# A change to a kernel

A Trainium2 kernel in raw Bass. Each change is traced through the code before it is run; then its result is given, and at the end why.

## The inputs

From the reference program:

~~~python
D_MODEL = 1024
BATCH = 1
SEQ = 512
DEPTH = 2
N_HEADS = 4
HEAD_DIM = D_MODEL // N_HEADS
BLOCK = 128
D_FF = 2816
N_EXPERTS = 8
TOP_K = 2
D_FF_EXPERT = D_FF // 4
PLE_DIM = 256
N_A = DEPTH // 2
N_B = DEPTH - N_A
N_DENSE = (DEPTH + 1) // 2
N_MOE = DEPTH // 2
DEEPNORM_ALPHA = (2.0 * DEPTH) ** 0.25
DEEPNORM_BETA = (8.0 * DEPTH) ** -0.25
FORGET_BIAS_INIT = 2.0
LN_EPS = 1e-5
kernel_name = "yoco_stickbreak_fox_moe_deepnorm"
_drawn_inputs = setup_inputs
def setup_inputs(seed: int = 0) -> dict:
    key = jax.random.key(seed)
    ks = jax.random.split(key, 20)
    d = D_MODEL
    f32 = jnp.float32
    sd = d ** -0.5
    beta = DEEPNORM_BETA
    nrm = lambda k, shape: jax.random.normal(k, shape, f32)
    x = nrm(ks[0], (BATCH, SEQ, d))
    p = nrm(ks[1], (DEPTH, BATCH, SEQ, PLE_DIM))
    qkv_col_scale = jnp.concatenate([jnp.ones((2 * d,), f32), jnp.full((d,), beta, f32)])
    a_w_qkv = nrm(ks[2], (N_A, d, 3 * d)) * sd * qkv_col_scale
    a_w_o = nrm(ks[3], (N_A, d, d)) * sd * beta
    kvf_col_scale = jnp.concatenate([jnp.ones((d,), f32), jnp.full((d,), beta, f32),
                                     jnp.ones((N_HEADS,), f32)])
    kvf_w = nrm(ks[4], (d, 2 * d + N_HEADS)) * sd * kvf_col_scale
    kvf_b_f = FORGET_BIAS_INIT + 0.1 * nrm(ks[5], (N_HEADS,))
    b_w_q = nrm(ks[6], (N_B, d, d)) * sd
    b_w_o = nrm(ks[7], (N_B, d, d)) * sd * beta
    ffn_w_gu = nrm(ks[8], (N_DENSE, d, 2 * D_FF)) * sd
    ffn_w_down = nrm(ks[9], (N_DENSE, D_FF, d)) * (D_FF ** -0.5) * beta
    moe_w_router = nrm(ks[10], (N_MOE, d, N_EXPERTS)) * sd
    moe_w_gu = nrm(ks[11], (N_MOE, N_EXPERTS, d, 2 * D_FF_EXPERT)) * sd
    moe_w_down = nrm(ks[12], (N_MOE, N_EXPERTS, D_FF_EXPERT, d)) * (D_FF_EXPERT ** -0.5) * beta
    ple_w_proj = nrm(ks[13], (DEPTH, PLE_DIM, d)) * (PLE_DIM ** -0.5) * beta
    ple_w_gate = nrm(ks[14], (DEPTH, d, d)) * sd
    ln_g = 1.0 + 0.02 * nrm(ks[15], (DEPTH, 2, d))
    ln_b = 0.02 * nrm(ks[16], (DEPTH, 2, d))
    return {"x": x, "p": p, "a_w_qkv": a_w_qkv, "a_w_o": a_w_o,
            "kvf_w": kvf_w, "kvf_b_f": kvf_b_f, "b_w_q": b_w_q, "b_w_o": b_w_o,
            "ffn_w_gu": ffn_w_gu, "ffn_w_down": ffn_w_down,
            "moe_w_router": moe_w_router, "moe_w_gu": moe_w_gu, "moe_w_down": moe_w_down,
            "ple_w_proj": ple_w_proj, "ple_w_gate": ple_w_gate,
            "ln_g": ln_g, "ln_b": ln_b}
def setup_inputs(seed=0):
    import zlib
    import numpy as np
    out = dict(_drawn_inputs(seed))
    spreads = {}
    factors = {'kvf_b_f': 64.0}
    for name, (base, spread) in spreads.items():
        noise = np.random.default_rng([zlib.crc32(name.encode()), seed]).standard_normal(out[name].shape)
        drawn = base * np.exp(spread * noise) if base else spread * noise
        out[name] = jnp.asarray(drawn.astype(out[name].dtype))
    for name, factor in factors.items():
        out[name] = (out[name] * factor).astype(out[name].dtype)
    return out
~~~

## The kernel

This version passes the check below. Parts that the changes do not touch are left out, as marked.

~~~python
from contextlib import ExitStack
import concourse.bass as bass
from concourse import mybir
F32 = mybir.dt.float32
R32 = mybir.dt.float32r
U32 = mybir.dt.uint32
I32 = mybir.dt.int32
ACT = mybir.ActivationFunctionType
ALU = mybir.AluOpType
AX = mybir.AxisListType
P = 128
SEQ = 512
D = 1024
KD = D // P
TT = SEQ // P
H = 4
DH = D // H
# ... lines 18 to 20 left out
NE = 8
FE = 704
# ... lines 23 to 30 left out
SCALE = 1.0 / float(DH) ** 0.5
# ... lines 32 to 36 left out
DEEP = 4
# ... lines 38 to 41 left out
PHASES = [
    ("q0", 8, KD * P), ("k0", 8, KD * P), ("v0", 8, 4 * 256), ("o0", 8, KD * P),
    ("ple0", 4, KP * P), ("gu", 2 * KF, KD * P), ("down", 16, KF // 2 * P), ("proj0", 4, KP * P), ("gate0", 8, KD * P),
    ("q1", 8, KD * P), ("k1", 8, KD * P), ("v1", 8, 4 * 256), ("o1", 8, KD * P),
# ... lines 46 to 68 left out
    return nc.Fori(0, NE, engines=[eng.engine], hint_back_edge=True)
# ... lines 70 to 93 left out
for _name in ("q0", "k0", "v0", "o0", "gu", "down", "proj0", "gate0", "q1", "k1", "v1", "o1", "proj1", "turn", "gate1"):
# ... lines 95 to 97 left out
for _name in ("q0", "k0", "gu", "q1", "k1"):
    OUT_HI[_name] = _n
    _n += COUNT[_name]
EARLY = ("q0", "o0", "gu", "gate0", "q1", "o1")
VALUES = ("v0", "v1")
LAG = {"q0": 3, "gu": 0, "gate0": 0, "q1": 4}
# ... lines 104 to 127 left out
def build(nc, x, p, a_w_qkv, a_w_o, kvf_w, kvf_b_f, b_w_q, b_w_o, ffn_w_gu, ffn_w_down,
          moe_w_router, moe_w_gu, moe_w_down, ple_w_proj, ple_w_gate, ln_g, ln_b, out):
    with ExitStack() as ctx:
        base = (nc.sbuf_base + 63) // 64 * 64
        place = [base]
        def at(name, shape, dt, offset):
            return nc.alloc_sbuf_tensor_at(name, shape, dt, offset=offset)
        def sb(name, shape, dt=F32):
            n = 4
            for s in shape[1:]:
                n *= s
            t = at(name, shape, dt, place[0])
            place[0] += (n + 31) // 32 * 32
            return t
# ... lines 142 to 159 left out
        clip_b = sb("clip_b", [P, P])
        ln_rows = sb("ln_rows", [64, P])
        ln_cols = sb("ln_cols", [P, 64])
        w_f = sb("w_f", [P, KD, H])
        w_r = sb("w_r", [P, KD, NE])
        b_f = sb("b_f", [P, H])
        zb = at("zb", [P, TRI], F32, place[0])
        ln_a = at("ln_a", [P, TRI], F32, place[0])
        sp_wide = at("sp_wide", [P, SEQ], F32, place[0] + 4 * TRI)
        y_mem = place[0]
        p_tok = sb("p_tok", [P, TT, PD])
        f_row = at("f_row", [H, SEQ], F32, place[0])
        h_tmp = [sb(f"h_tmp{i}", [P, SEQ]) for i in range(2)]
        y_sum = h_tmp[0]
        proj_raw = [raw[3][:, 0:512], raw[3][:, 512:1024], raw[3][:, 1024:1536], h_tmp[1][:, :]]
        eps = sb("eps", [P, 1])
        settled = sb("settled", [P, 1])
        head_rows = sb("head_rows", [P, H])
        f_abs = sb("f_abs", [P, TT, H])
        f_pre = sb("f_pre", [P, TT, H])
        neg_max = sb("neg_max", [P, TT])
# ... lines 181 to 189 stand in the diff
        g_diff = sb("g_diff", [P, TT])
        g_exp = sb("g_exp", [P, TT])
        g_sum = sb("g_sum", [P, TT])
        g_one = sb("g_one", [P, TT])
        g_two = sb("g_two", [P, TT])
        lanes = sb("lanes", [P, NE])
        lane_slots = sb("lane_slots", [P, NE])
        slot_f = sb("slot_f", [P, 2, TT])
        slot_i = sb("slot_i", [P, 2, TT], I32)
        part_i = [sb(f"part_i{i}", [P, 2, TT], I32) for i in range(2)]
        tiles_f = [sb(f"tiles_f{i}", [P, NE + 1]) for i in range(2)]
        tiles_i = sb("tiles_i", [P, NE + 1], I32)
        place_f = sb("place_f", [P, 2, TT])
        place_i = sb("place_i", [P, SLOT_TILES], I32)
        token_i = sb("token_i", [P, SLOT_TILES], I32)
        G = (place[0] + 63) // 64 * 64
        KB = 1024
        assert G + 96 * KB <= nc.sbuf_usable_end, (G, nc.sbuf_usable_end)
        x_tok = at("x_tok", [P, TT, D], F32, G)
        neg_incl_f = at("neg_incl_f", [P, P], F32, G + 90 * KB)
        q_hi = at("q_hi", [P, KD, SEQ], R32, G)
        q_lo = at("q_lo", [P, KD, SEQ], R32, G + 16 * KB)
        k_hi = at("k_hi", [P, KD, SEQ], R32, G + 32 * KB)
        k_lo = at("k_lo", [P, KD, SEQ], R32, G + 48 * KB)
# ... lines 214 to 219 left out
        xn_hi = at("xn_hi", [P, KD, SEQ], R32, G + 68 * KB)
        xn_lo = at("xn_lo", [P, KD, SEQ], R32, G + 32 * KB)
        ws_hi = at("ws_hi", [P, KD * P], R32, G + 52 * KB)
        ws_lo = at("ws_lo", [P, KD * P], R32, G + 56 * KB)
        e_hi = at("e_hi", [P, 4 * 256], R32, work0)
        e_lo = at("e_lo", [P, 4 * 256], R32, work0 + 16 * KB)
        proj_first = at("proj_first", [P, 4, SEQ], F32, work0 + 24 * KB)
        def embed_split(name, j):
            if name == "ple0":
                c = slice(CH - 512 + j // 2 * 256, CH - 256 + j // 2 * 256)
                return w_hi[j % 2][:, c], w_lo[j % 2][:, c]
            c = slice(j * 256, (j + 1) * 256)
            return e_hi[:, c], e_lo[:, c]
        pt_hi = [at(f"pt_hi{l}", [P, KP, SEQ], R32, G + (88, 48)[l] * KB) for l in range(2)]
        pt_lo = [at(f"pt_lo{l}", [P, KP, SEQ], R32, G + (92, 44)[l] * KB) for l in range(2)]
        sq = [at(f"sq{k}", [P, SEQ], F32, G + (52 + 2 * k) * KB) for k in range(KD)]
        rstd = at("rstd", [P, SEQ], F32, G + 84 * KB)
        he = at("he", [P, TT, KE * P], F32, G + 16 * KB)
        het_hi = at("het_hi", [P, KE, SEQ], R32, G + 28 * KB)
        het_lo = at("het_lo", [P, KE, SEQ], R32, G + 40 * KB)
        xg = at("xg", [P, TT, D], F32, G + 52 * KB)
# ... lines 241 to 246 stand in the diff
        place_d = at("place_d", [P, 2, TT], F32, G + 92 * KB + 576)
        gather_i = at("gather_i", [P, TT], I32, G + 92 * KB + 608)
        store_i = at("store_i", [P, TT], I32, G + 92 * KB + 640)
        lane_hot = at("lane_hot", [P, 2, TT, P], F32, G + 16 * KB)
        tile_hot = at("tile_hot", [P, 2, TT, SLOT_TILES], F32, G + 20 * KB)
        lane_ids = at("lane_ids", [P, P], F32, G + 42 * KB)
        tile_ids = at("tile_ids", [P, SLOT_TILES], F32, G + 43 * KB)
        spare = at("spare", [P, 1], F32, G + 43 * KB + 256)
        proj_hi = [at(f"proj_hi{j}", [P, 512], R32, G + (32, 36, 40, 22)[j] * KB) for j in range(RAW)]
        proj_lo = [at(f"proj_lo{j}", [P, 512], R32, G + (34, 38, 30, 25)[j] * KB) for j in range(RAW)]
        logits_e = at("logits_e", [NE, SEQ], F32, G + 94 * KB)
        place_c = at("place_c", [P, SLOT_TILES], F32, G + 93 * KB + 256)
        past = [at(f"past{i}", [P, SLOT_TILES], F32, G + 93 * KB + 512 + 256 * i) for i in range(2)]
        w_hi += [at(f"w_hi{i}", [P, CH], R32, G + (68 + 12 * (i - SPLIT)) * KB) for i in range(SPLIT, DEEP)]
        w_lo += [at(f"w_lo{i}", [P, CH], R32, G + (74 + 12 * (i - SPLIT)) * KB) for i in range(SPLIT, DEEP)]
        y_part = at("y_part", [P, 4, SEQ], F32, G + 40 * KB)
        y_rest = y_part[0:HALF, :, 2 * P:SEQ]
        g_row = at("g_row", [P, D], F32, G + 52 * KB)
        b_row = at("b_row", [P, D], F32, G + 56 * KB)
        y_one = at("y_one", [P, TT, D], F32, G + 16 * KB)
# ... lines 267 to 298 left out
        small_loaded = sem("small_loaded")
# ... lines 300 to 311 left out
        consts = sem("consts")
# ... lines 313 to 367 left out
        router_scaled = sem("router_scaled")
# ... lines 369 to 436 left out
        def _(sp_eng):
# ... lines 438 to 447 left out
            for part in range(4):
                f = slice(part * 256, (part + 1) * 256)
                sp_eng.dma_start(x_tok[:, :, f], xr[:, :, f]).then_inc(x_loaded[part], 16)
                if part < 2:
                    load_q(0, 0, part, False)
# ... lines 453 to 470 left out
            def load_small():
                sp_eng.dma_start(w_f[:, :, :], cols(kvf_w, 2 * D, H)).then_inc(small_loaded, 16)
                sp_eng.dma_start(w_r[:, :, :], cols(moe_w_router[0], 0, NE)).then_inc(small_loaded, 16)
                sp_eng.dma_start(b_f[:, :], kvf_b_f.rearrange("(a h) -> a h", a=1).to_broadcast([P, H])).then_inc(small_loaded, 16)
# ... lines 475 to 485 left out
            quads(sp_eng, "k0", from_cols(a_w_qkv[0], D))
# ... lines 487 to 494 left out
            quads(sp_eng, "q1", from_cols(b_w_q[0], 0))
            quads(sp_eng, "k1", from_cols(kvf_w, 0))
            quads(sp_eng, "v1", v_step(kvf_w, D))
            quads(sp_eng, "o1", from_cols(b_w_o[0], 0))
# ... lines 499 to 512 left out
            with experts(nc, sp_eng) as e:
                for c in range(6):
                    k0, nk, col = c % 3 * 3, (3, 3, 2)[c % 3], c // 3 * FE
                    if c == 4:
                        sp_eng.wait_ge(xg_loaded, 16 * TT)
                    src = moe_w_gu[0][bass.ds(e, 1), k0 * P:(k0 + nk) * P, col:col + FW]
# ... lines 519 to 529 left out
                for c in range(4):
                    full, r0, col = (3, 2)[c // 2], c // 2 * 3 * P, c % 2 * 512
                    raw_free(e, 8 + c)
                    src = moe_w_down[0][bass.ds(e, 1), r0:r0 + full * P, col:col + 512]
# ... lines 534 to 536 left out
                    if c >= 2:
                        src = moe_w_down[0][bass.ds(e, 1), (KE - 1) * P:FE, col:col + 512]
# ... lines 539 to 552 left out
            for row, w in ((g_row, ln_g), (b_row, ln_b)):
                sp_eng.dma_start(row[:, :], w.rearrange("l w d -> (l w) d")[3:4, :].to_broadcast([P, D])).then_inc(rows_loaded, 16)
# ... lines 555 to 573 left out
        def _(pool):
# ... lines 575 to 586 left out
            for t, op, fill, mult, step in cuts:
                pool.affine_select(out=t[:, :], in_=t[:, :], pattern=[[step, P]], compare_op=op, fill=fill,
                                   base=0, channel_multiplier=mult).then_inc(built, 1)
# ... lines 590 to 618 left out
            def store_rows(e, indexed_to):
                def store(n):
                    pool.wait_ge(banks_out, 8 * e + 16)
                    if n == 2:
                        y = y_tok[1][0:HALF, :].rearrange("p (k n) -> p k n", n=2 * P)
                        pool.tensor_tensor(y, y, y_rest, ALU.add).then_inc(y_added, 1)
# ... lines 625 to 649 left out
        def _(pe):
# ... lines 651 to 663 left out
            def tiles(name, m_hi, m_lo, ahead=0, slots=SPLIT, arriving=None, between={}, mixed_before=None):
                def step(q, i, j, last):
# ... lines 666 to 700 left out
                    if isinstance(i, int) and 4 * i + j in between:
                        between[4 * i + j]()
# ... lines 703 to 716 left out
            def mean(n):
                name = ("o0", "down", "o1")[n]
# ... lines 719 to 749 left out
            def embed_rows(j, part=range(TT)):
# ... lines 751 to 757 left out
                for t in part:
# ... lines 759 to 762 left out
                if part[-1] == TT - 1:
# ... lines 764 to 779 left out
            tiles("q0", x_hi, x_lo, arriving=0, between={3: turn_ln})
            tiles("k0", x_hi, x_lo, ahead=1)
            def scores_a(h):
                for g, n in enumerate(reversed(range(TT))):
                    if h:
                        pe.wait_ge(a_ready, TT * (h - 1) + g + 1)
                    else:
                        pe.wait_ge(drained, DRAINED["k0"] + 4 + g + 1)
                        pe.wait_ge(masks, 1)
                    for d in range(DT):
                        f = DT * h + d
                        mm3(bank[g][:, 0:WID[n]], k_hi[:, f, n * P:(n + 1) * P], k_lo[:, f, n * P:(n + 1) * P],
                            q_hi[:, f, n * P:], q_lo[:, f, n * P:], d == 0, False)
# ... lines 793 to 830 left out
            tiles("o0", q_hi, q_lo, mixed_before=0, between={6: lambda: turn_p(0)})
# ... lines 832 to 860 left out
            tiles("q1", x_hi, x_lo, arriving=2 * KD, ahead=1)
            pe.wait_ge(small_loaded, 48)
# ... lines 863 to 878 left out
            tiles("k1", x_hi, x_lo, ahead=1, between={0: turn_f, 3: add_gates})
            def scores_b(h):
                pe.wait_ge(sides_ready, h + 1)
                for m in range(TT):
# ... lines 883 to 886 left out
                    for d in range(DT):
                        f = DT * h + d
                        mm3(bank[m][:, 0:WB[m]], q_hi[:, f, m * P:(m + 1) * P], q_lo[:, f, m * P:(m + 1) * P],
                            k_hi[:, f, 0:WB[m]], k_lo[:, f, 0:WB[m]], d == 0, False)
# ... lines 891 to 920 left out
            tiles("o1", q_hi, q_lo, mixed_before=KD, between={6: lambda: turn_p(1)})
# ... lines 922 to 924 left out
            pe.wait_ge(router_scaled, 3)
            pe.matmul(bank[6][:, TT * NE:(TT + 1) * NE], ones[:, :], b_part[:, :], start=True, stop=True).then_inc(bias_done, 1)
            for k in range(KD):
                pe.wait_ge(centred, 2 * KD + k + 1)
                pe.matmul(bank[7][0:NE, :], w_r[:, k, :], x_exact[:, k, :], start=k == 0, stop=k == KD - 1).then_inc(routed, 1)
# ... lines 930 to 947 left out
            for m in range(TT):
                mm = pe.matmul(bank[7][:, (m + 1) * NE:(TT + 1) * NE].rearrange("p (t e) -> p t e", e=NE), ones[:, :],
                               sel_any[:, m:m + 1, :].to_broadcast([P, TT - m, NE]), start=False, stop=m == TT - 1,
# ... lines 951 to 991 left out
            def x_columns(o, t, n, kk, c, w):
                m_hi, m_lo = w_hi[c % DEEP][:, w], w_lo[c % DEEP][:, w]
# ... lines 994 to 1094 left out
            with nc.body("pe_expert_close", valid_engines=pe_only):
                nc.regs_alu(turn, turn, 1, op=ALU.add)
# ... lines 1097 to 1137 left out
        def _(act):
# ... lines 1139 to 1164 left out
            def deep_ahead(q, i, j):
                if 4 * i + j + DEEP - 1 < COUNT["gate1"]:
                    c = 4 * q + j + DEEP - 1
                    act.wait_ge(raw_loaded[c % RAW], 16 * (c // RAW + 1))
                    act.wait_ge(chunk_done, c + 1 - DEEP)
                    act.copy(w_hi[c % DEEP][:, 0:SIZE["gate1"]], raw[c % RAW][:, 0:SIZE["gate1"]]).then_inc(hi_ready, 1)
            def tiles_hi(name, dst, scale=1.0, between={}):
                def step(q, i, j, last):
# ... lines 1173 to 1175 left out
                    if isinstance(i, int) and 4 * i + j in between:
                        between[4 * i + j]()
# ... lines 1178 to 1196 left out
            def residual_hi(name, n):
                def step(q, i, j, last):
# ... lines 1199 to 1211 left out
                    if name == "o1" and last:
# ... lines 1213 to 1219 left out
            def affine_tile(n, k):
                g, b = ln_cols[:, n * KD + k:n * KD + k + 1], ln_cols[:, 32 + n * KD + k:33 + n * KD + k]
# ... lines 1222 to 1227 left out
            def shift_exact(k):
                act.activation(x_exact[:, k, :], x_exact[:, k, :], ACT.Identity,
                               bias=ln_cols[:, 32 + k:33 + k]).then_inc(affine, 1)
# ... lines 1231 to 1235 left out
            def norm(n):
# ... lines 1237 to 1251 left out
                act.wait_ge(consts, CONSTS)
# ... lines 1253 to 1264 left out
            def gate(layer, n):
                name = f"gate{layer}"
                def step(q, i, j, last):
# ... lines 1268 to 1272 left out
                    if last:
                        second_early("q1")
# ... lines 1275 to 1284 left out
            tiles_hi("q0", q_hi, SCALE)
            tiles_hi("k0", k_hi)
            def mix_high(l, h):
                act.wait_ge(mixed, KD * l + DT * (h + 1))
                for d in range(DT):
                    act.copy(q_hi[:, DT * h + d, :], bank[6 + d][:, :]).then_inc(mix_hi, 1)
# ... lines 1291 to 1339 left out
            tiles_hi("q1", q_hi, SCALE)
# ... lines 1341 to 1348 left out
            tiles_hi("k1", k_hi, between={1: gate_logs})
# ... lines 1350 to 1369 left out
            second_early("o1")
            mix_high(1, H - 1)
            residual_hi("o1", 2)
# ... lines 1373 to 1417 left out
            def deep_hi(e, c):
                e, c = (e, c) if c < 12 else (e + 1, c - 12)
                j, s = c % DEEP, ring[c % SLOTS]
                act.wait_ge(raw_loaded[c % SLOTS], 16 * slot_loads(e, c))
                act.wait_ge(chunk_done, L0 + 12 * e + c + 1 - DEEP)
# ... lines 1423 to 1434 left out
            def until_turned(e, count_e):
                def body(n):
                    for c in range(10):
                        deep_hi(e, c + DEEP - 1)
# ... lines 1439 to 1467 left out
            def second_product(e, count_e):
                def body(n):
                    for c in range(2, 4):
                        deep_hi(e, 8 + c + DEEP - 1)
# ... lines 1472 to 1550 left out
        def _(dve):
# ... lines 1552 to 1573 left out
            def deep_ahead(q, i, j):
                if 4 * i + j + DEEP - 1 < COUNT["gate1"]:
                    c, n = 4 * q + j + DEEP - 1, SIZE["gate1"]
                    dve.wait_ge(hi_ready, c + 1)
                    minus(w_lo[c % DEEP][:, 0:n], raw[c % RAW][:, 0:n], w_hi[c % DEEP][:, 0:n].bitcast(F32)
                          ).then_inc(lo_ready, 1)
            def low(dst, psum, hi, scale=1.0):
                return dve.scalar_tensor_tensor(out=dst, in0=psum, scalar=scale, in1=hi.bitcast(F32),
                                                op0=ALU.mult, op1=ALU.subtract)
            def tiles_lo(name, hi, lo, scale=1.0, between={}):
                def step(q, i, j, last):
                    ahead(name, q, j, last)
                    dve.wait_ge(out_hi, OUT_HI[name] + 4 * i + j + 1)
                    low(lo[:, 4 * i + j, :], bank[j][:, :], hi[:, 4 * i + j, :], scale).then_inc(drained, 1)
                    if isinstance(i, int) and 4 * i + j in between:
                        between[4 * i + j]()
                quads(dve, name, step, peel=True)
# ... lines 1591 to 1594 left out
                c = slice(g * 256, (g + 1) * 256)
                for b in range(2):
                    dve.wait_ge(v_hi_ready, 2 * (H * l + g) + b + 1)
                    low(v_lo[:, 2 * b:2 * b + 2, c], bank[4 + b][:, :].rearrange("p (t n) -> p t n", t=2),
                        v_hi[:, 2 * b:2 * b + 2, c]).then_inc(v_ready, 1)
            def mask(cut):
                dve.tensor_copy(turn_r[:, :], ident[:, :])
                dve.tensor_copy(mask_r[:, :], cut[:, :]).then_inc(masks, 1)
            def sum_exact(k, psum):
                dve.scalar_tensor_tensor(out=x_exact[:, k, :], in0=x_exact[:, k, :], scalar=ALPHA, in1=psum,
                                         op0=ALU.mult, op1=ALU.add).then_inc(summed, 1)
            def add_residual(n, k, psum):
                sum_exact(k, psum)
                if 0 < k < KD - 1:
                    dve.wait_ge(summed, KD * n + k + 1)
                    if k > 1:
                        dve.wait_ge(gathered, (KD - 2) * n + k - 1)
                    before = x_exact[:, 0, :] if k == 1 else y_sum[:, :]
                    dve.tensor_tensor(y_sum[:, :], before, x_exact[:, k, :], ALU.add).then_inc(gathered, 1)
                return dve.nop()
            def embed_lo(name, j):
                hi, lo = embed_split(name, j)
                dve.wait_ge(hi_ready, BASE[name] + j + 1)
                minus(lo, raw[j][:, 0:256], hi.bitcast(F32)).then_inc(lo_ready, 1)
            def residual(name, n):
                def step(q, i, j, last):
                    if name == "o0" and last:
                        for c in range(RAW):
                            embed_lo("ple0", c)
                        turned_p(0)
                        split_lo(BASE["gu"] // RAW, 0, SIZE["gu"])
                    elif name == "down" and last:
                        for c in range(RAW):
                            embed_lo("proj0", c)
                        split_lo(BASE["gate0"] // RAW, 0, SIZE["gate0"])
                    else:
                        ahead(name, q, j, last)
                    if name == "o1" and last:
                        turned_p(1)
                    if name != "down":
                        dve.wait_ge(chunk_done, 4 * q + j + 1)
                        add_residual(n, 4 * i + j, bank[j][:, :]).then_inc(drained, 1)
                    elif j % 2:
                        dve.wait_ge(chunk_done, 4 * q + j + 1)
                        dve.wait_ge(affine, KD)
                        add_residual(n, 2 * i + j // 2, bank[j // 2][:, :]).then_inc(drained, 2)
                quads(dve, name, step, peel=True, unrolled=True)
            def norm(n):
                dve.wait_ge(mean_done, n + 1)
                for k in range(KD):
                    minus(x_exact[:, k, :], x_exact[:, k, :], bank[MEAN_BANK[n]][:, :]).then_inc(centred, 1)
                for k in (4, 6):
                    dve.wait_ge(squared, KD * n + k + 2)
                    dve.tensor_tensor(sq[k][:, :], sq[k][:, :], sq[k + 1][:, :], ALU.add).then_inc(paired, 1)
                if n == 0:
                    second_early("gu")
                if n == 1:
                    second_early("gate0")
                if n == 2:
                    for j in range(1, RAW):
                        split_lo(BASE["proj1"] // RAW, j, SIZE["proj1"])
                dve.wait_ge(rstd_ready, n + 1)
                dve.wait_ge(squared, KD * (n + 1))
                def scale(k):
                    if n == 2:
                        dve.tensor_tensor(sq[k][:, :], x_exact[:, k, :], rstd[:, :], ALU.mult).then_inc(normed, 1)
                    else:
                        dve.scalar_tensor_tensor(out=x_exact[:, k, :], in0=x_exact[:, k, :],
                                                 scalar=ln_cols[:, n * KD + k:n * KD + k + 1], in1=rstd[:, :],
                                                 op0=ALU.mult, op1=ALU.mult).then_inc(normed, 1)
                def low_tile(k):
                    if n != 2:
                        dve.wait_ge(shifted, KD * n + k + 1)
                        hi, lo = ((x_hi, x_lo), (xn_hi, xn_lo))[n]
                        dve.scalar_tensor_tensor(out=lo[:, k, :], in0=x_exact[:, k, :],
                                                 scalar=ln_cols[:, 32 + n * KD + k:33 + n * KD + k],
                                                 in1=hi[:, k, :].bitcast(F32), op0=ALU.add, op1=ALU.subtract
# ... lines 1672 to 1685 left out
            def gate(layer):
                name = f"gate{layer}"
                def step(q, i, j, last):
# ... lines 1689 to 1693 left out
                    if last:
                        second_early("q1")
# ... lines 1696 to 1699 left out
                    dve.tensor_tensor(proj[:, k, :], source, sig[:, k, :], ALU.mult).then_inc(drained, 1)
                    dve.wait_ge(drained, DRAINED[name] + k + 1)
                    dve.scalar_tensor_tensor(out=x_exact[:, k, :], in0=x_exact[:, k, :],
                                             scalar=ln_cols[:, 32 + KD + k:33 + KD + k], in1=proj[:, k, :],
                                             op0=ALU.add, op1=ALU.add).then_inc(embedded, 1)
                    if k:
                        embedded_lo(k - 1)
                quads(dve, name, step)
                embedded_lo(KD - 1)
            dve.wait_ge(built, BUILT)
            dve.memset(eps[:, :], EPS)
            dve.tensor_scalar(neg_ones[:, :], ones[:, :], -1.0, None, ALU.mult)
            dve.tensor_copy(neg_incl[:, :], neg_incl_f[:, :]).then_inc(consts, 1)
            for k in range(KD):
                dve.wait_ge(turned_hi, k + 1)
                low(x_lo[:, k, :], bank[4 + k % 4][:, :], x_hi[:, k, :]).then_inc(turned_lo, 1)
                if k == 3:
                    split_lo(0, 1, SIZE["q0"])
                dve.tensor_copy(x_exact[:, k, :], bank[4 + k % 4][:, :]).then_inc(turned_out, 1)
                if k == 0:
                    split_lo(0, 0, SIZE["q0"])
            def copy_ln():
                dve.wait_ge(turned, KD + 1)
# ... lines 1723 to 1739 stand in the diff
                    dve.wait_ge(mix_hi, DT * h + d + 1)
                    low(q_lo[:, f, :], bank[6 + d][:, :], q_hi[:, f, :]).then_inc(mix_lo, 1)
            for h in range(H):
                if h:
                    value_lo(0, h - 1)
                for g, group in enumerate(((3, 2, 1), (0,))):
                    dve.wait_ge(logged, 2 * h + g + 1)
                    for n in group:
                        dst = sp_narrow[h][:, OFF[n] - SEQ:OFF[n] - SEQ + WID[n]] if n else sp_wide[:, :]
                        op = dve.scalar_tensor_tensor(out=dst, in0=bank[TT - 1 - n][:, 0:WID[n]], scalar=0.0,
                                                      in1=ln_a[:, OFF[n]:OFF[n] + WID[n]], op0=ALU.max, op1=ALU.add)
                    op.then_inc(sp_ready, 1)
                split_value(0, 2 * h + 1)
                for g, (part, full) in enumerate(((narrow[h], sp_narrow[h]), (wide[h], sp_wide))):
                    dve.wait_ge(sp_hi_ready, 2 * h + g + 1)
                    minus(part[1][:, :], full[:, :], part[0][:, :].bitcast(F32)).then_inc(sp_lo_ready, 1)
                if h:
                    mix_low(h - 1)
                for g, (part, lo, hi) in enumerate(((narrow[h], SEQ, TRI), (wide[h], 0, SEQ))):
                    dve.wait_ge(a_ready, TT * h + (TT - 1, TT)[g])
                    if g == 0:
                        dve.wait_ge(tail_done, TT * (h + 1))
                    dve.tensor_copy(part[0][:, :], ln_a[:, lo:hi]).then_inc(a_hi_ready, 1)
                    dve.wait_ge(a_hi_ready, 2 * h + g + 1)
                    minus(part[1][:, :], ln_a[:, lo:hi], part[0][:, :].bitcast(F32)).then_inc(a_lo_ready, 1)
                split_value(0, 2 * h + 2)
            value_lo(0, H - 1)
            second_early("o0")
            mix_low(H - 1)
            residual("o0", 0)
            norm(0)
            def gu_step(q, i, j, last):
                ahead("gu", q, j, last)
                if j % 2 == 0:
                    return
                m, t = 2 * i + j // 2, h_tmp[j // 2]
                dve.wait_ge(gated, m + 1)
                dve.tensor_tensor(t[:, :], t[:, :], bank[j][:, :], ALU.mult).then_inc(hidden, 1)
                dve.wait_ge(out_hi, OUT_HI["gu"] + 2 * (m + 1))
                minus(h_lo[:, m, :], t[:, :], h_hi[:, m, :].bitcast(F32)).then_inc(drained, 2)
            quads(dve, "gu", gu_step, peel=True)
            residual("down", 1)
            norm(1)
            dve.wait_ge(small_loaded, 48)
            dve.tensor_copy(w_f_hi[:, :, :], w_f[:, :, :]).then_inc(f_split, 1)
# ... lines 1785 to 1791 stand in the diff
                dve.wait_ge(f_turned, 1)
                dve.wait_ge(small_loaded, 48)
                for t in range(TT):
                    op = dve.tensor_tensor(f_pre[:, t, :], bank[5][:, t * H:(t + 1) * H], b_f[:, :], ALU.add)
                op.then_inc(f_step, 1)
                dve.memset(log_f[:, :, :], 0.0).then_inc(side_step, 1)
                dve.tensor_reduce(head_rows[:, :], ident[:, :].rearrange("p (g r) -> p r g", g=4)[:, 0:H, :], AX.X, ALU.add)
                dve.memset(s_all[0:64, :], 1.0)
                for t in range(TT):
                    dve.tensor_copy(t_side[64:128, t * P:(t + 1) * P], ones[64:128, :])
                dve.nop().then_inc(side_step, 1)
                mask(clip_b)
            def gate_lows():
                dve.wait_ge(f_act, 1)
                dve.tensor_scalar(f_pre[:, :, :], f_pre[:, :, :], 0.0, None, ALU.min).then_inc(f_step, 1)
                dve.wait_ge(f_step, 3)
                dve.wait_ge(f_act, 3)
                dve.wait_ge(side_step, 2)
                for g in range(4):
                    op = minus(log_f[:, :, 32 * g:32 * g + H], f_pre[:, :, :], f_abs[:, :, :])
                op.then_inc(f_step, 1)
            def sides():
# ... lines 1814 to 1818 left out
                dve.tensor_scalar(s_all[64:96, :], s_side[0][64:96, :].bitcast(F32), -1.0, None, ALU.mult)
                dve.tensor_tensor(s_all[96:128, :], s_side[0][96:128, :].bitcast(F32), c[96:128, :], ALU.subtract)
                low(t_side[32:64, :], c[32:64, :], t_side[32:64, :]).then_inc(side_step, 1)
            def head_sides():
                dve.wait_ge(side_step, 4)
                for h in range(H):
                    dve.tensor_scalar(s_side[h][:, :], s_all[:, :], head_rows[:, h:h + 1], None, ALU.mult
                                      ).then_inc(sides_ready, 1)
            tiles_lo("k1", k_hi, k_lo, between={1: gate_sums, 2: gate_lows, 4: sides, 5: head_sides})
            def max_b(h, m):
                dve.wait_ge(z2_done, TT * h + m + 1)
                dve.tensor_reduce(neg_max[:, m:m + 1], bank[m][:, 0:WB[m]], AX.X, ALU.max, negate=True).then_inc(max_ready, 1)
            def weights_b(h, m):
# ... lines 1832 to 1836 left out
                dve.tensor_scalar(z, z, row_inv[:, m:m + 1], None, ALU.mult).then_inc(w_ready, 1)
# ... lines 1838 to 1856 left out
            second_early("o1")
            mix_low(2 * H - 1)
            residual("o1", 2)
# ... lines 1860 to 1866 left out
            dve.tensor_copy(b_logit[:, :], bank[6][:, TT * NE:(TT + 1) * NE]).then_inc(router_scaled, 1)
            dve.wait_ge(routed, KD)
            dve.tensor_tensor(logits_e[:, :], bank[7][0:NE, :], rstd[0:NE, :], ALU.mult).then_inc(route_step, 1)
            dve.wait_ge(logits_turned, 1)
            dve.wait_ge(router_scaled, 4)
            dve.tensor_tensor(logits[:, :, :], bank[6][:, 0:TT * NE].rearrange("p (t e) -> p t e", e=NE),
                              b_logit[:, :].rearrange("p (o e) -> p o e", o=1).to_broadcast([P, TT, NE]), ALU.add
# ... lines 1874 to 1886 left out
            for c in range(2):
                op = dve.tensor_tensor(sel[:, c, :, :], lanes[:, :].rearrange("p (o e) -> p o e", o=1).to_broadcast([P, TT, NE]),
                                       top_f[:, :, c:c + 1].to_broadcast([P, TT, NE]), ALU.is_equal)
            op.then_inc(route_step, 1)
            dve.wait_ge(route_step, 7)
            dve.tensor_tensor(sel_any[:, 0:TT, :], sel[:, 0, :, :], sel[:, 1, :, :], ALU.add).then_inc(route_step, 1)
            dve.wait_ge(ranked, 1)
            op = dve.tensor_tensor(slot_all[:, :, :], bank[7][:, 0:TT * NE].rearrange("p (t e) -> p t e", e=NE),
                                   lane_slots[:, :].rearrange("p (o e) -> p o e", o=1).to_broadcast([P, TT, NE]), ALU.add)
# ... lines 1896 to 1899 left out
            dve.tensor_scalar(tiles_f[0][:, 0:NE], counts, float(P), 1.0, ALU.is_gt, ALU.add).then_inc(slot_step, 1)
            dve.wait_ge(slot_step, 2)
            for c in range(2):
                dve.tensor_tensor(sel[:, c, :, :], sel[:, c, :, :], slot_all[:, :, :], ALU.mult)
            dve.scalar_tensor_tensor(out=tiles_f[1][:, 0:NE], in0=counts, scalar=1.5 * P, in1=tiles_f[0][:, 0:NE],
                                     op0=ALU.is_gt, op1=ALU.add).then_inc(slot_step, 1)
            dve.wait_ge(slot_step, 3)
            for c in range(2):
                dve.tensor_reduce(slot_f[:, c, :], sel[:, c, :, :], AX.X, ALU.add)
            dve.scalar_tensor_tensor(out=tiles_f[0][:, 0:NE], in0=counts, scalar=3.0 * P, in1=tiles_f[1][:, 0:NE],
                                     op0=ALU.is_gt, op1=ALU.add).then_inc(slot_step, 1)
# ... lines 1911 to 1921 left out
            dve.scalar_tensor_tensor(out=place_d[:, :, :], in0=place_f[:, :, :], scalar=-2.0 * SEQ, in1=part_f[0][:, :, :],
                                     op0=ALU.add, op1=ALU.subtract).then_inc(split_step, 1)
            dve.wait_ge(split_step, 3)
            dve.wait_ge(built, BUILT + 3)
            def each(ids, n):
                return ids[:, :].rearrange("p (o n) -> p o n", o=1).to_broadcast([P, TT, n])
            def all_of(values, c, n):
                return values[:, c, :].rearrange("p (t o) -> p t o", o=1).to_broadcast([P, TT, n])
            for c in range(2):
                op = dve.tensor_tensor(tile_hot[:, c, :, :], each(tile_ids, SLOT_TILES), all_of(part_f[1], c, SLOT_TILES),
                                       ALU.is_equal)
            op.then_inc(split_step, 1)
            dve.tensor_tensor(lane_hot[:, 0, :, :], each(lane_ids, P), all_of(part_f[0], 0, P), ALU.is_equal)
            dve.wait_ge(split_step, 4)
            for c in range(2):
                op = dve.tensor_tensor(tile_hot[:, c, :, :], tile_hot[:, c, :, :], all_of(place_d, c, SLOT_TILES), ALU.mult)
            op.then_inc(one_hot, 1)
            dve.tensor_tensor(lane_hot[:, 1, :, :], each(lane_ids, P), all_of(part_f[0], 1, P), ALU.is_equal).then_inc(one_hot, 1)
            first_lo(0)
            def read_list():
                dve.wait_ge(list_done, 1)
                dve.tensor_scalar(place_c[:, :], bank[6][:, 0:SLOT_TILES], spare[:, 0:1], None, ALU.add).then_inc(list_step, 1)
                dve.wait_ge(list_step, 1)
                dve.tensor_copy(place_i[:, :], place_c[:, :])
                for i in range(2):
                    op = dve.tensor_scalar(past[i][:, :], place_c[:, :], float(SEQ * (i + 1)), -float(SEQ), ALU.is_ge, ALU.mult)
                op.then_inc(list_step, 1)
                dve.wait_ge(list_step, 2)
                dve.tensor_tensor(past[0][:, :], past[0][:, :], past[1][:, :], ALU.add).then_inc(list_step, 1)
                dve.wait_ge(list_step, 3)
                dve.tensor_tensor(token_i[:, :], past[0][:, :], place_c[:, :], ALU.add).then_inc(list_ready, 1)
# ... lines 1953 to 1956 left out
            dve.tensor_scalar(g_sum[:, :], g_exp[:, :], 1.0, None, ALU.add).then_inc(gate_step, 1)
# ... lines 1958 to 1960 left out
            dve.tensor_tensor(g_two[:, :], g_exp[:, :], g_one[:, :], ALU.mult).then_inc(gate_step, 1)
# ... lines 1962 to 1979 left out
                                op = low(x_lo[:, k, s], src, x_hi[:, k, s])
                        op.then_inc(xg_ready, share(t, n))
                by_tiles(dve, count_e, body)
            def deep_lo(e, c):
                e, c = (e, c) if c < 12 else (e + 1, c - 12)
                j, s = c % DEEP, ring[c % SLOTS]
                dve.wait_ge(hi_ready, L0 + 12 * e + c + 1)
                n = chunk_size(c)
                minus(w_lo[j][:, 0:n], s[:, 0:n], w_hi[j][:, 0:n].bitcast(F32)).then_inc(lo_ready, 1)
            def turned_lo_parts(e, half, n):
                for t in range(n):
                    k, s = hidden_tiles(half), slice(t * P, (t + 1) * P)
                    dve.wait_ge(het_hi_ready, 8 * e + half * TT + t + 1)
                    src = bank[hidden_bank(half, t, n)][:, 0:len(range(KE)[k]) * P].rearrange("p (k t) -> p k t", t=P)
                    if n > 2 and half == t == 0:
                        dve.wait_ge(y_free, e + 1)
                    if packed(t, n):
                        op = low(het_hi[:, k, P + HALF:2 * P], src[:, :, 0:HALF], het_hi[:, k, P:P + HALF])
                    else:
                        op = low(het_lo[:, k, s], src, het_hi[:, k, s])
                    op.then_inc(het_ready, share(t, n))
# ... lines 2001 to 2007 stand in the diff
                                dve.tensor_tensor(he[0:HALF, 1, 0:FW], he[0:HALF, 2, 0:FW], bank[1][0:HALF, :], ALU.add
                                                  ).then_inc(packed_sum, 1)
                            else:
                                dve.nop().then_inc(packed_sum, 3)
                        if c == 5:
                            dve.wait_ge(chunk_done, 4 * q0 + 12 * e + 6)
                            for t in range(n):
                                if packed(t, n):
                                    o, up = he[0:HALF, 1, 0:FW], he[0:HALF, 3, 0:FW]
                                    dve.wait_ge(packed_moved, 3 * e + 2)
                                    dve.tensor_tensor(up, up, bank[5][0:HALF, :], ALU.add).then_inc(packed_sum, 1)
                                    dve.wait_ge(packed_sum, 3 * e + 2)
                                else:
                                    o, up = he[:, t, 0:FW], bank[4 + t][:, :]
                                dve.wait_ge(silu_ready, 8 * e + t + 1)
                                dve.tensor_tensor(o, o, up, ALU.mult).then_inc(he_ready, share(t, n))
                        if c == 7:
                            dve.wait_ge(chunk_done, 4 * q0 + 12 * e + 8)
                            if n == 2:
                                both = he[0:HALF, 2, 0:2 * FR]
                                dve.wait_ge(packed_moved, 3 * e + 3)
                                dve.tensor_tensor(both, both, bank[3][0:HALF, 0:2 * FR], ALU.add).then_inc(packed_sum, 1)
                            for t in range(n):
                                if packed(t, n):
                                    o, up = he[0:HALF, 1, FW:FE], he[0:HALF, 2, FR:2 * FR]
                                else:
                                    o, up = he[:, t, FW:FE], bank[rest_bank(t, n)][:, FR:2 * FR]
                                dve.wait_ge(silu_ready, 8 * e + TT + t + 1)
# ... lines 2036 to 2041 stand in the diff
            with experts(nc, dve) as e:
                here, after = count(e), count(e + 1)
                until_turned(e, here)
                x_low(e + 1, after)
                for c in (12, 13, 14):
                    deep_lo(e, c)
            def gate_low(c):
                n = SIZE["gate1"]
                dve.wait_ge(hi_ready, BASE["gate1"] + c + 1)
                if c >= RAW:
                    dve.wait_ge(lo_ready, low_count(NE, c - RAW))
                minus(gate_lo[c][:, 0:n], ring[c if c < SLOTS else c - RAW][:, 0:n], gate_hi[c][:, 0:n].bitcast(F32)).then_inc(lo_ready, 1)
            def combine(t):
                dve.wait_ge(y_first_loaded[t], 16)
                dve.wait_ge(x_scaled, t + 1)
                dve.scalar_tensor_tensor(out=y_one[:, t, :], in0=y_one[:, t, :], scalar=g_one[:, t:t + 1],
                                         in1=x_back[t][:, :], op0=ALU.mult, op1=ALU.add).then_inc(first_added, 1)
                dve.wait_ge(first_added, t + 1)
                dve.wait_ge(y_loaded[t], 16)
                dve.scalar_tensor_tensor(out=y_two[:, t, :], in0=y_two[:, t, :], scalar=g_two[:, t:t + 1],
                                         in1=y_one[:, t, :], op0=ALU.mult, op1=ALU.add, accum_out=row_stats[:, 0, t:t + 1]
                                         ).then_inc(second_added, 1)
                dve.wait_ge(second_added, t + 1)
                dve.tensor_scalar(row_stats[:, 1, t:t + 1], row_stats[:, 0, t:t + 1], -1.0 / D, None, ALU.mult
                                  ).then_inc(centre_ready, 1)
            def gain(t):
                dve.wait_ge(centre_ready, t + 1)
                dve.scalar_tensor_tensor(out=y_one[:, t, :], in0=y_two[:, t, :], scalar=row_stats[:, 1, t:t + 1],
                                         in1=g_row[:, :], op0=ALU.add, op1=ALU.mult).then_inc(gained, 1)
            def finish_norm(t):
# ... lines 2072 to 2075 left out
                for h in range(2):
                    f = slice(h * 512, (h + 1) * 512)
                    dve.scalar_tensor_tensor(out=y_two[:, t, f], in0=y_one[:, t, f], scalar=row_stats[:, 4, t:t + 1],
                                             in1=b_row[:, f], op0=ALU.mult, op1=ALU.add).then_inc(x3_ready, 1)
# ... lines 2080 to 2084 left out
            def output(t):
                for h in range(2):
                    f = slice(h * 512, (h + 1) * 512)
                    dve.wait_ge(sig_ready, 2 * t + h + 1)
                    dve.tensor_tensor(y_one[:, t, f], x_back[t][:, f], proj_tok[:, t, f], ALU.mult).then_inc(gate_scaled, 1)
                    dve.wait_ge(gate_scaled, 2 * t + h + 1)
                    dve.tensor_tensor(y_one[:, t, f], y_one[:, t, f], y_two[:, t, f], ALU.add).then_inc(out_ready, 1)
# ... lines 2092 to 2132 left out
~~~

## The check

Each version is built for the chip and then run in the instruction-level simulator with its race detector on. The run must end, and the outputs must be finite and agree with the reference within bounds. A version can fail by a data race, a semaphore race, a deadlock, NaN or inf, wrong values, a read of memory that it has not written, or a refusal by the build. The simulator fills memory that was never written with NaN and refuses most reads of bytes that still belong to an earlier tile. The race detector takes semaphore waits and drains, with what follows from them, as order. Queue order serves between TensorE's matmuls and transposes, except in the row-tile case below; on another engine it does not order a compute instruction's write after an earlier compute instruction's read, whatever the distance. It also counts as data races, when nothing orders them, two engines on one PSUM bank and 32-partition quadrant, reads included; two matmuls from different row tiles of one tiling mode into one bank and quadrant; and two Pool instructions in which different Q7 cores both read or both write the same 16 partitions, the cores being counted from each operand's start partition. A wait on an engine's compute instruction covers its earlier compute instructions. Most reads of SBUF or PSUM bytes last written under another tensor's name are refused, padding included.

## Change 1, to the kernel above

~~~diff
--- before.py
+++ after.py
@@ -181,9 +181,6 @@
         row_sum = sb("row_sum", [P, TT])
         row_inv = sb("row_inv", [P, TT])
         logits = sb("logits", [P, TT, NE])
-        r_part = sb("r_part", [P, KD, NE])
-        b_part = sb("b_part", [P, NE])
-        b_logit = sb("b_logit", [P, NE])
         top = sb("top", [P, TT, NE])
         top_at = sb("top_at", [P, TT, NE], U32)
         top_f = sb("top_f", [P, TT, 2])
@@ -241,6 +238,9 @@
         x_rows = at("x_rows", [P, TT, D], F32, G + 68 * KB)
         y_tok = [at(f"y_tok{t}", [P, D], F32, (y_mem if t < 2 else G + 8 * KB) + 4 * t * KB) for t in range(TT)]
         sel = at("sel", [P, 2, TT, NE], F32, G + 92 * KB)
+        r_part = at("r_part", [P, KD, NE], F32, G + 92 * KB)
+        b_part = at("b_part", [P, NE], F32, G + 92 * KB + 256)
+        b_logit = at("b_logit", [P, NE], F32, G + 92 * KB + 288)
         sel_any = at("sel_any", [P, TT + 1, NE], F32, G + 92 * KB + 768)
         slot_all = at("slot_all", [P, TT, NE], F32, G + 92 * KB + 384)
         part_f = [at(f"part_f{i}", [P, 2, TT], F32, G + 92 * KB + 512 + 32 * i) for i in range(2)]
@@ -1723,17 +1723,7 @@
                 dve.tensor_copy(ln_cols[:, :], bank[4][:, 0:64]).then_inc(consts, 1)
             tiles_lo("q0", q_hi, q_lo, SCALE, between={3: copy_ln})
             mask(floor_a)
-            def scale_router():
-                def each(col):
-                    return ln_cols[:, col:col + KD].rearrange("p (k o) -> p k o", o=1).to_broadcast([P, KD, NE])
-                part = r_part[:, :, :]
-                dve.wait_ge(small_loaded, 48)
-                dve.wait_ge(consts, 2)
-                dve.tensor_tensor(part, w_r[:, :, :], each(32 + 2 * KD), ALU.mult).then_inc(router_scaled, 1)
-                dve.wait_ge(router_scaled, 1)
-                dve.tensor_tensor(w_r[:, :, :], w_r[:, :, :], each(2 * KD), ALU.mult).then_inc(router_scaled, 1)
-                dve.tensor_reduce(b_part[:, :], part.rearrange("p k e -> p e k"), AX.X, ALU.add).then_inc(router_scaled, 1)
-            tiles_lo("k0", k_hi, k_lo, between={4: scale_router})
+            tiles_lo("k0", k_hi, k_lo)
             def mix_low(h):
                 for d in range(DT):
                     f = DT * (h % H) + d
@@ -1785,7 +1775,17 @@
             dve.wait_ge(f_split, 1)
             minus(w_f_lo[:, :, :], w_f[:, :, :], w_f_hi[:, :, :].bitcast(F32)).then_inc(f_split, 1)
             gate(0)
-            tiles_lo("q1", q_hi, q_lo, SCALE)
+            def scale_router():
+                def each(col):
+                    return ln_cols[:, col:col + KD].rearrange("p (k o) -> p k o", o=1).to_broadcast([P, KD, NE])
+                part = r_part[:, :, :]
+                dve.wait_ge(small_loaded, 48)
+                dve.wait_ge(consts, 2)
+                dve.tensor_tensor(part, w_r[:, :, :], each(32 + 2 * KD), ALU.mult).then_inc(router_scaled, 1)
+                dve.wait_ge(router_scaled, 1)
+                dve.tensor_tensor(w_r[:, :, :], w_r[:, :, :], each(2 * KD), ALU.mult).then_inc(router_scaled, 1)
+                dve.tensor_reduce(b_part[:, :], part.rearrange("p k e -> p e k"), AX.X, ALU.add).then_inc(router_scaled, 1)
+            tiles_lo("q1", q_hi, q_lo, SCALE, between={2: scale_router})
             dve.wait_ge(f_done, 1)
             dve.tensor_copy(f_row[:, :], bank[4][0:H, :]).then_inc(f_step, 1)
             def gate_sums():
@@ -2001,7 +2001,8 @@
             def until_turned(e, count_e):
                 def body(n):
                     for c in range(9):
-                        deep_lo(e, c + DEEP - 1)
+                        if c < 5:
+                            deep_lo(e, c + DEEP - 1)
                         if c == 2:
                             if n == 2:
                                 dve.wait_ge(packed_moved, 3 * e + 1)
@@ -2036,6 +2037,8 @@
                                 dve.tensor_tensor(o, o, up, ALU.mult).then_inc(he_ready, share(t, n))
                         if c in (6, 8):
                             turned_lo_parts(e, c // 8, n)
+                        if c >= 5:
+                            deep_lo(e, c + DEEP - 1)
                 by_tiles(dve, count_e, body)
             first_lo(2)
             x_low(0, count(0))
~~~

### Trace

1. The hunks in order.
 - `r_part`, `b_part` and `b_logit` leave the private `sb` area, whose start positions shift down by 256 + 32 + 32 = 320 bytes.
 - The same names return inside region G. `r_part` (8·8·4 = 256 bytes) covers G+92 KB+0..256, `b_part` +256..288 and `b_logit` +288..320.
 - `scale_router` leaves `tiles_lo("k0")`, where it ran after tile 4. It touches `small_loaded`, `consts`, `router_scaled`, `ln_cols` and `w_r`.
 - The same body goes into `tiles_lo("q1")`, after tile 2.
 - In `until_turned` on VectorE, `deep_lo(c + 3)` stays first for c = 0..4 and moves behind the other work for c = 5..8. It touches `hi_ready`, `lo_ready` and `w_lo`.

2. The counts of the moved block. It waits for `small_loaded` 48 (three loads of 16) and `consts` 2, which is long met by q1. `router_scaled` goes to 1; the wait for 1 orders the in-place write of `w_r` after the first read of it. It then reaches 2 and 3. Much later PE waits for `router_scaled` 3, and the copy to `b_logit` raises it to 4. VectorE waits for 4 before reading `b_logit`. The sequence is unchanged, and in the printed lines no wait on `router_scaled` stands between k0 and q1. The reduce reads `r_part` after the wait for 1. Closed by `dve.wait_ge(router_scaled, 1)`.

3. Does q1 tile 2 wait on anything that needs a later VectorE step? `tiles_lo` calls `between[4*i+j]` after `drained` is raised for tile 2. All three waits of the block concern earlier events, so there is no cycle.

4. Is the new place free when it is written? `pt_lo[0]` starts at G+92 KB. With PD = 256, KP is 2, so it takes 2·512·4 = 4 KB, up to G+96 KB. PE reads it for the layer-0 embedding products, whose phases "ple0" and "proj0" both stand before "gate0" and "q1". At q1 tile 2 VectorE has waited for `out_hi`, which ACT raises from a bank that PE filled. A wait on a compute instruction covers its engine's earlier compute instructions, so those reads are behind. `pt_lo[1]` is at G+44 KB. The early write does not race with them.

5. Who writes these bytes between q1 and the reads? The reads come after o1: `pe.matmul(bank[6]..., ones, b_part[:, :])`. Between them lie k1, v1, scores, mixing and o1. Among the printed tensors of that time are `q_hi` 0..16 KB, `q_lo` 16..32, `k_hi` 32..48 and `k_lo` 48..64. `v_hi` and `v_lo` are allocated in omitted lines, so their place has to come from space.

6. Their size: `v_lo[:, 2 * b:2 * b + 2, c]` with b up to 1 and `c = slice(g * 256, (g + 1) * 256)`, g up to 3, addresses 4 blocks of 1024 values. That is 16 KB for each of `v_hi` and `v_lo`, 32 KB together.

7. Could they be outside G? The assertion puts G+96 KB within the usable end. The Trainium skill's SBUF page gives about 208 KB usable per partition, so at most 112 KB lies below G.
 - `x_exact`, `x_hi` and `x_lo` are each [P, 8, 512] at 4 bytes, 48 KB. All three live through v1: x hi/lo feed the projections and `x_exact` waits for the residual.
 - They also live through gu, whose hidden tensors of 22·2 KB = 44 KB each need 88 KB. That fits G+0..88 KB exactly below `pt_hi[0]` at 88.
 - Four `raw` slots of at least 1536 values (`raw[3][:, 1024:1536]`) take 24 KB.
 - `w_hi[j % 2]` and `w_lo[j % 2]` show at least two slots besides those in G. The placement step of 6 KB between hi and lo gives CH = 1536, so these are another 24 KB.
 - `p_tok` (4 KB) and two `h_tmp` (4 KB) add 8 KB.
 The sum is 104 KB, leaving at most 8 KB before the masks and small tensors. Not even one 16 KB v tensor fits there.

8. Could they sit lower in G? At v1, G+0..64 KB is held by q and k, which the scores still read for every head; q_hi/q_lo later receive the mixed heads. Only G+64..96 KB is left, exactly 32 KB. So one of the two v tensors covers G+80..96 KB. Its token block 3 begins at 80 + 3·4 = 92 KB. Columns 0..63 of that block are the bytes of `r_part`, 64..71 those of `b_part`, and 72..79 those of `b_logit`.

9. The write: for l = 1, g = 0, b = 1 the slice is blocks 2..3, columns 0..255. ACT writes `v_hi` before raising `v_hi_ready`, then VectorE does `low(v_lo[:, 2 * b:2 * b + 2, c], ...)`. Whichever tensor is in the upper 16 KB, all 32 bytes of `b_part` are overwritten on all 128 partitions. `r_part` is already consumed, so only `b_part` matters.

10. Could this write instead precede `scale_router`? No: "v1" follows "k1" and "q1" in `PHASES`, and VectorE reaches `tiles_lo("q1")` with the block inside before k1 and layer 1's values. No later line recomputes `b_part`. Is the overwrite a race first? The q1 step raises `drained`, and attention follows it through `drained`, banks and `v_hi_ready`; the later semaphore from VectorE covers its reduce. Layer-1 scores also wait for `sides_ready`, from a still later VectorE step. The exact wait guarding the first v1 bank is omitted, but the order of consumption by banks gives no sign of an unordered pair. The PE read after o1 is behind the v writes through the attention's waits. What remains is an ordered overwrite followed by a read.

11. At the read, `b_part` covers bytes last written under the name of a v tensor. The check refuses such a read. Without that refusal the router bias would be value columns 64..71 of token block 3, so the result would still be wrong.

12. `b_logit` is written by VectorE from bank 6 after `bias_done` and read after `router_scaled` 4. `sel` lies at +0..256, `slot_all` at +384..512 and `part_f` from +512, so nothing printed hits +288..320 between. It closes.

13. The `deep_lo` move. At c = 5 VectorE waits for chunk 5, and low parts up to chunk 7 are already issued at c = 4. At c = 7 it waits for chunk 7, with low parts up to 9 issued. At c = 6 and 8 it waits for turned halves, with low parts to 8 and 10 in hand. The turn of half 1 takes its data from gate/up chunks 6 and 7; PE reaching chunk 11 first would need a schedule beyond that, and the lines are left out. `lo_ready` still rises in chunk order, and `hi_ready` still guards each `minus`. No fault is shown.

14. The only firm fault is the loss of `b_part` under layer 1's values, certain on every schedule. It should be met at the PE matmul that reads `b_part` after `router_scaled` 3. The forecast is a refused read of bytes that hold another tensor's data. The remaining doubt is that the v addresses are derived from space and not printed.

Verdict before the run: it reads memory that it has not written, or goes out of bounds (chance of passing: 7 in 100).

### Result

The version read memory that it had not written, or went out of bounds.

~~~text
RuntimeError: Attempt to read data for sbuf tensor b_part_155 (id: 112) accessed memory that's potentially conflicting with
  - v_lo_119 (line 134, 
~~~

## Trying a fix

Steps 8 to 11 found this fault. The message names b_part and v_lo, so v_lo is the tensor over G+92 KB+256..288. The offset given to b_part is at fault; it needs 32 bytes that stay private from q1 until the bias matmul.

~~~diff
--- before.py
+++ after.py
@@ -182,4 +182,5 @@
         row_inv = sb("row_inv", [P, TT])
         logits = sb("logits", [P, TT, NE])
+        b_part = sb("b_part", [P, NE])
         top = sb("top", [P, TT, NE])
         top_at = sb("top_at", [P, TT, NE], U32)
@@ -240,5 +241,4 @@
         sel = at("sel", [P, 2, TT, NE], F32, G + 92 * KB)
         r_part = at("r_part", [P, KD, NE], F32, G + 92 * KB)
-        b_part = at("b_part", [P, NE], F32, G + 92 * KB + 256)
         b_logit = at("b_logit", [P, NE], F32, G + 92 * KB + 288)
         sel_any = at("sel_any", [P, TT + 1, NE], F32, G + 92 * KB + 768)
~~~

A private b_part keeps its sums through layer 1. r_part is consumed inside scale_router, and b_logit is written only after bias_done, so both can stay in G. The private area regains 32 of 320 bytes and remains below the size that already fitted. Semaphore counts do not change. The remaining risk is a fault hidden behind the first: an unprinted user of b_logit's bytes, or a wait cycle from the later deep_lo calls. Chance of passing: 88 in 100.

The patched version passed the check.

The run confirms that `b_part` back in `sb` cures the fault, and it meets no second one in the check; the patched version was not run on a chip. It adds no wait and gives up 32 of the 320 bytes that the change took from the private area. Filling `b_part` in G after layer 1's last use of `v_lo` would be another place to mend; it would need a look at the left-out lines for later users of those bytes. The `deep_lo` move was not run alone.

## Why change 1 failed

The rule comes from the check's text: most reads of SBUF or PSUM bytes last written under another tensor's name are refused. Order does not help, because PE's wait for `router_scaled` 3 counts the fill and says nothing of what lands on the bytes later. Before the change `b_part` had `sb` bytes of its own, so an early fill was safe. A chip would be harmed too (not run): by the code, the bias is replaced by low parts of values. The size of the error is unknown.

The trace in hindsight. Steps 8 and 9 decided it, and the run agrees with them: by their placement, block 3 of the upper tensor begins at 80 + 12 = 92 KB, and `b_part` follows 256 bytes, or 64 values, later. Steps 5 to 8 rested on left-out allocations and worked by a space sum. Steps 10 and 13 also leaned on left-out waits. The message settles which tensor it was, and that the refused read is what the check reports. It does not print where `v_lo` starts, so G+80 KB stays derived. With that start, step 11's "value columns 64..71" are their low parts. The move of `deep_lo` in step 13 and the places of `r_part` and `b_logit` in G stay in the patched version, which passed; that settles the doubt about them for the simulator alone.

To carry over. When a small tensor moves from private space into a shared region, list every tensor written over those bytes between its producer and its last reader. Waits that are all met early do not protect the contents.
